# A change to a kernel

A Trainium2 kernel in Tile. Each change is traced through the code before it is run; then its result is given, and at the end why.

## The inputs

From the reference program:

~~~python
D_MODEL = 2048
BATCH = 1
SEQ = 512
DEPTH = 1
D_HGRN = D_MODEL // 2
HGRN_HEAD_DIM = 128
HGRN_HEADS = D_HGRN // HGRN_HEAD_DIM
D_CONV = D_MODEL - D_HGRN
D_MIX = D_HGRN + D_CONV
CONV_WIDTH = 3
CHUNK = 64
D_FF = -(-8 * D_MODEL // (3 * 256)) * 256
EPS = 1e-6
SPLIT_SIZES = (D_HGRN, D_HGRN, D_HGRN, D_HGRN, D_HGRN, D_CONV, D_CONV, D_CONV)
D_IN_PROJ = sum(SPLIT_SIZES)
SPLIT_OFFSETS = [int(o) for o in np.cumsum(SPLIT_SIZES)[:-1]]
kernel_name = "bidir_hgrn2_shortconv_hybrid"
_drawn_inputs = setup_inputs
def setup_inputs(seed: int = 0) -> dict:
    key = jax.random.key(seed)
    ks = jax.random.split(key, 12)
    f32 = jnp.float32
    nrm = lambda k, shape, fan_in: jax.random.normal(k, shape, f32) * (fan_in ** -0.5)
    return {
        "x": jax.random.normal(ks[0], (BATCH, SEQ, D_MODEL), f32),
        "attn_norm_w": 1.0 + 0.02 * jax.random.normal(ks[1], (DEPTH, D_MODEL), f32),
        "w_in": nrm(ks[2], (DEPTH, D_MODEL, D_IN_PROJ), D_MODEL),
        "lb_fwd": 0.1 * jax.random.normal(ks[3], (DEPTH, D_HGRN), f32),
        "lb_bwd": 0.1 * jax.random.normal(ks[4], (DEPTH, D_HGRN), f32),
        "hgrn_norm_w": 1.0 + 0.02 * jax.random.normal(ks[5], (DEPTH, D_HGRN), f32),
        "conv_w": nrm(ks[6], (DEPTH, CONV_WIDTH, D_CONV), CONV_WIDTH),
        "w_out": nrm(ks[7], (DEPTH, D_MIX, D_MODEL), D_MIX),
        "ffn_norm_w": 1.0 + 0.02 * jax.random.normal(ks[8], (DEPTH, D_MODEL), f32),
        "w_gate_up": nrm(ks[9], (DEPTH, D_MODEL, 2 * D_FF), D_MODEL),
        "w_down": nrm(ks[10], (DEPTH, D_FF, D_MODEL), D_FF),
        "final_norm_w": 1.0 + 0.02 * jax.random.normal(ks[11], (D_MODEL,), f32),
    }
def setup_inputs(seed=0):
    import zlib
    import numpy as np
    out = dict(_drawn_inputs(seed))
    spreads = {}
    factors = {'hgrn_norm_w': 7.588, 'ffn_norm_w': 4.744, 'final_norm_w': 2.903}
    for name, (base, spread) in spreads.items():
        noise = np.random.default_rng([zlib.crc32(name.encode()), seed]).standard_normal(out[name].shape)
        drawn = base * np.exp(spread * noise) if base else spread * noise
        out[name] = __import__('jax').numpy.asarray(drawn.astype(out[name].dtype))
    for name, factor in factors.items():
        out[name] = (out[name] * factor).astype(out[name].dtype)
    return out
~~~

## The kernel

This version passes the check below. Parts that the changes do not touch are left out, as marked.

~~~python
import math
from contextlib import ExitStack
import concourse.bass as bass
import concourse.tile as tile
from concourse import mybir
F32 = mybir.dt.float32
F32R = mybir.dt.float32r
I32 = mybir.dt.int32
AF = mybir.ActivationFunctionType
ALU = mybir.AluOpType
PSUM = bass.MemoryType.PSUM
DRAM = bass.MemoryType.DRAM
P = 128
T = 512
DM = 2048
KT = DM // P
# ... lines 17 to 26 left out
CG = 3
DFF = 5632
FT = DFF // P
EPS = 1e-6
H = T // 2
QW = 8 * P
NJ = [8, 8, 6]
# ... lines 34 to 41 stand in the diff
def vap(t, off, dims):
    a = t[:]
    return bass.AP(a.tensor, a.offset + off, [list(a.ap[0])] + [list(d) for d in dims])
class K:
    def __init__(self, ctx, tc):
        self.tc, self.nc, self.ctx = tc, tc.nc, ctx
        self.n = 0
        self.const = self.pool(ctx, "const", 1)
        self.wp = self.pool(ctx, "wp", 3)
        self.dp = self.pool(ctx, "dp", 1, DRAM)
    def pool(self, ctx, name, bufs, space=None, **kw):
        if space is not None:
            kw["space"] = space
        return ctx.enter_context(self.tc.tile_pool(name=name, bufs=bufs, **kw))
    def nm(self, s):
        self.n += 1
        return f"{s}_{self.n}"
    def slot(self, dt=F32, pool=None):
        return (pool or self.tp).tile([P, T], dt, tag="s", name=self.nm("s"))
    def pair(self):
        return self.tp.tile([P, 2, 2, H], F32, tag="d", name=self.nm("d"), bufs=DPF)
    def bank(self, tag):
        return self.ps.tile([P, T], F32, tag=tag, name=self.nm(tag), bufs=self.banks[tag])
# ... lines 65 to 111 left out
    def sub(self, out, a, b):
        self.nc.vector.tensor_tensor(out=out, in0=a, in1=b, op=ALU.subtract)
    def add(self, out, a, b):
        self.nc.vector.tensor_tensor(out=out, in0=a, in1=b, op=ALU.add)
    def mul(self, out, a, b):
        self.nc.vector.tensor_tensor(out=out, in0=a, in1=b, op=ALU.mult)
    def split(self, hi, lo, src):
        self.nc.scalar.copy(hi, src)
        self.sub(lo, src, hi.bitcast(F32))
    def split_scaled(self, hi, lo, src, w):
        self.nc.scalar.activation(hi, src, AF.Copy, scale=w)
        self.nc.vector.scalar_tensor_tensor(out=lo, in0=src, scalar=w, in1=hi.bitcast(F32),
                                            op0=ALU.mult, op1=ALU.subtract)
    def hl(self, src, w=None, pool=None):
        pool = pool or self.sp
        hi, lo = self.slot(F32R, pool), self.slot(F32R, pool)
        if w is None:
            self.split(hi, lo, src)
        else:
            self.split_scaled(hi, lo, src, w)
        return hi, lo
    def load(self, dram, n=DM, pieces=1):
        raw = self.wp.tile([P, DM], F32, tag="raw", name=self.nm("raw"), bufs=RAWB)
        c = n // pieces
        for i in range(pieces):
            s = slice(i * c, (i + 1) * c)
            self.nc.sync.dma_start(out=raw[:, s], in_=dram[:, s])
        return raw
    def wsplit(self, src, n=QW, pieces=1):
        hi = self.wp.tile([P, QW], F32R, tag="hi", name=self.nm("hi"), bufs=HLB)
        lo = self.wp.tile([P, QW], F32R, tag="lo", name=self.nm("lo"), bufs=HLB)
        c = n // pieces
        for i in range(pieces):
            s = slice(i * c, (i + 1) * c)
            self.split(hi[:, s], lo[:, s], src[:, s])
        return hi, lo
    def weights(self, dram, n=DM, pieces=1):
        raw = self.load(dram, n, pieces)
        p = max(1, pieces * QW // n)
        return [self.wsplit(raw[:, c:min(c + QW, n)], min(QW, n - c), p) for c in range(0, n, QW)]
    def mm3(self, out, ahi, alo, bhi, blo, start, stop, **kw):
        mm = self.nc.tensor.matmul
        mm(out, ahi, bhi, start=start, stop=False, **kw)
        mm(out, ahi, blo, start=False, stop=False, **kw)
        mm(out, alo, bhi, start=False, stop=stop, **kw)
# ... lines 157 to 163 stand in the diff
            if tick:
                tick()
        return ps
    def rstd_steps(self, sq, n, tn=T, plus=None, keep=None, over=None, fill=lambda n: None):
        nc = self.nc
        g = tn // P
        ps = self.bank("m")
        sqs = sq if isinstance(sq, list) else [sq]
        for i in range(g):
            for m, s in enumerate(sqs):
                nc.tensor.matmul(ps[:, i:i + 1], s[:, i * P:(i + 1) * P], self.ones[:, 0:1],
                                 start=m == 0, stop=m == len(sqs) - 1)
        ms = self.const.tile([P, 4], F32, tag="rs_ms", name=self.nm("ms"), bufs=2)
        fill(3)
        if keep is not None:
            nc.vector.tensor_copy(out=keep, in_=ps[:, :g])
        if plus is not None:
            self.add(ms, ps[:, :g], plus)
        nc.vector.tensor_scalar(out=ms[:, :g], in0=ps[:, :g] if plus is None else ms,
                                scalar1=1.0 / n, scalar2=EPS, op0=ALU.mult, op1=ALU.add)
        rc = self.const.tile([P, 4], F32, tag="rs_rc", name=self.nm("rc"), bufs=2)
        nc.gpsimd.tensor_tensor(out=rc[:, :g], in0=ms[:, :g], in1=self.mhalf[:, :g], op=ALU.pow)
        if over is not None:
            nc.vector.reciprocal(out=ms[:, :g], in_=over[:, :g])
            self.mul(rc[:, :g], rc[:, :g], ms[:, :g])
        fill(2)
        diag = self.slot()
        nc.vector.tensor_tensor(
            out=vap(diag, 0, [[P, g], [1, P]]), in0=vap(self.ident, 0, [[0, g], [1, P]]),
            in1=vap(rc, 0, [[1, g], [0, P]]), op=ALU.mult)
# ... lines 194 to 197 left out
    def stationary(self, Kt, B):
        kc = self.slot()
        self.nc.scalar.copy(vap(kc, 0, [[2 * B, T // (2 * B)], [B, 2], [1, B]]),
                            vap(Kt, 0, [[2 * B, T // (2 * B)], [T + B, 2], [1, B]]))
        return kc
    def recurrence(self, q, Kt, T1, V, res):
        nc = self.nc
        rp = self.rp
        Qt = rp.tile([P, 2, T], F32, tag="Q", name=self.nm("Q"))
        self.mul(Qt[:, 0, :], q, T1[:, 1, :])
# ... lines 208 to 223 left out
        for lb in range(9):
            B = 1 << lb
            if B < P:
                ps = self.bank("r")
# ... lines 228 to 231 left out
            elif B == P:
                ps = self.bank("r")
                for g in range(4):
                    d = g % 2
                    t = g ^ 1
                    nc.tensor.matmul(ps[:, g * P:(g + 1) * P], Kt[:, d, g * P:(g + 1) * P],
                                     Qt[:, 1 - d, t * P:(t + 1) * P], start=True, stop=True)
            else:
                for d in range(2):
                    ps = self.bank("r")
                    tq = 256 * (1 - d)
                    for j in range(2):
                        s = 2 * d + j
                        nc.tensor.matmul(ps[:, j * 256:(j + 1) * 256],
                                         Kt[:, d, s * P:(s + 1) * P],
                                         Qt[:, 1 - d, tq:tq + 256], start=True, stop=True)
                    nc.scalar.copy(A[:, 2 * d:2 * d + 2, tq:tq + 256],
                                   vap(ps, 0, [[256, 2], [1, 256]]))
                break
            np_ = T // (2 * B)
            kap = vap(Kt, 0, [[T + B, 2], [2 * B, np_], [1, B]])
            self.mul(kap, kap, vap(Tl, 1, [[n - 1, 2], [2, np_], [0, B]]))
            if 2 * B < P:
                kc = self.stationary(Kt, 2 * B)
            qb = vap(Qt, 0, [[2 * B, np_], [1, B]])
            self.mul(qb, qb, vap(Tl, n + 1, [[2, np_], [0, B]]))
            qf = vap(Qt, T + B, [[2 * B, np_], [1, B]])
            self.mul(qf, qf, vap(Tl, 0, [[2, np_], [0, B]]))
            if B < P:
                Tn = rp.tile([P, 2, n // 2], F32, tag=f"T{n // 2}", name=self.nm("T"))
                self.mul(Tn, vap(Tl, 0, [[n, 2], [2, n // 2]]), vap(Tl, 1, [[n, 2], [2, n // 2]]))
                Tl, n = Tn, n // 2
                nc.vector.copy_predicated(Ad, vap(self.masks, lb * P, [[0, 4], [1, P]]),
                                          vap(ps, 0, [[P, 4], [1, P]]))
            else:
                nc.scalar.copy(vap(A, P, [[1280, 2], [384, 2], [1, P]]),
                               vap(ps, 0, [[256, 2], [128, 2], [1, P]]))
# ... lines 269 to 271 left out
        for s in range(4):
            nc.tensor.matmul(po, V(s), A[:, s, :], start=(s == 0), stop=(s == 3))
        res.append(po)
def body(tc, xT, small, wi, wp, wo, wg, wd, out):
# ... lines 276 to 284 stand in the diff
        fd = k.dp.tile([4, 8, P, T], F32, name="fd")
        md = k.dp.tile([KT, P, T], F32, name="md")
        gd = k.dp.tile([NH, P, T], F32, name="gd")
        zd = k.dp.tile([3, P, T], F32, name="zd")
# ... lines 289 to 291 left out
        E = mybir.EngineType
        by_hand = {E.PE, E.DVE, E.Activation}
        k.R = k.slot(pool=k.sp)
        k.rk = k.const.tile([P, 4], F32, name="rk")
# ... lines 296 to 302 stand in the diff
        h = heads(k, ctx, hT, ws, zs, wi, wp, gd, qd, vd, md)
        with tc.manual_schedule(engines=by_hand):
# ... lines 305 to 313 stand in the diff
    nc = k.nc
    col = lambda i: k.sm[:, i:i + 1]
    neg = k.const.tile([P, 8], F32, name="neg")
    nc.vector.tensor_scalar_mul(out=neg, in0=k.sm[:, C_ATT + 8:C_ATT + 16], scalar1=-1.0)
    hT, F = {}, {}
    order = [j + 4 * i for i in (0, 2, 1, 3) for j in range(4)]
    def forms(j, xa, xb):
        w = col(C_ATT + 8 + j)
        stt = nc.vector.scalar_tensor_tensor
        b11, b12, b21, b22 = xa[:, :H], xa[:, H:], xb[:, :H], xb[:, H:]
        nc.scalar.activation(xa, xa, AF.Copy, scale=col(C_ATT + j))
        yield
        k.sub(b11, b12, b11)
        stt(out=b22, in0=b22, scalar=neg[:, j:j + 1], in1=b11, op0=ALU.mult, op1=ALU.add)
        stt(out=b21, in0=b21, scalar=w, in1=b22, op0=ALU.mult, op1=ALU.add)
        yield
        todo = []
# ... lines 331 to 337 stand in the diff
            k.sub(*t)
    later = []
    def work(n):
        for _ in range(n):
            if later:
                if next(later[0], "end") == "end":
                    later.pop(0)
    raw = [[k.wp.tile([P, DM], F32, tag="raw", name=k.nm("raw"), bufs=RAWB) for _ in range(2)]
           for _ in range(2)]
# ... lines 347 to 367 stand in the diff
            k.add(k.ssum, k.ssum, before)
        before = sq
        work(WORK)
        e = slice((kt % 4) * 256, (kt % 4 + 1) * 256)
        for i in range(2):
            for t in range(4):
                s = slice(t * P, (t + 1) * P)
                k.mm3(pss[i][t][:, :256], hT[kt][0][:, s], hT[kt][1][:, s], w[i][0][:, e],
                      w[i][1][:, e], n == 0, n == KT - 1)
        if kt >= 8:
            later.append(forms(kt - 8, xs[kt - 8], xs[kt]))
    k.add(k.ssum, k.ssum, before)
    ws = k.weights(wp[0])
    held = []
    for i in range(2):
        for t in range(4):
# ... lines 384 to 387 left out
                nc.vector.tensor_copy(out=h, in_=pss[i][t][:, :256])
            else:
                nc.scalar.copy(h, pss[i][t][:, :256])
            held.append(h)
# ... lines 392 to 398 stand in the diff
    def rows():
        rc, pb = next(rs)
        nc.scalar.copy(k.R, pb)
        nc.vector.tensor_copy(out=k.rk, in_=rc)
        for n, h in enumerate(held):
            nc.scalar.activation(h, h, AF.Copy, scale=k.rk[:, n % 4:n % 4 + 1])
            nc.sync.dma_start(out=vd[n], in_=h)
    def store(i):
        z = k.slot()
# ... lines 408 to 413 stand in the diff
            ticks[10] = lambda: next(rs)
        if i == 1:
            ticks[2] = rows
            ticks[5] = lambda: store(0)
        if i < 2:
            ticks[3] = lambda: ws.extend(k.weights(wp[i + 1]))
        else:
            b12 = load_b12(k, xT)
            ticks[2] = lambda: store(1)
            for j in range(8):
# ... lines 424 to 433 stand in the diff
            yield
# ... lines 435 to 443 stand in the diff
    got = []
    for j in range(0, 8, 2):
        x = k.slot()
        k.nc.sync.dma_start(out=vap(x, 0, [[H, 2], [1, H]]),
# ... lines 448 to 457 left out
def stream(k, hT, F, rest, xT, wp, gd, qd, md, zd):
# ... lines 459 to 464 left out
    def silu(z, out):
# ... lines 466 to 468 left out
        k.mul(z, z, s)
        nc.sync.dma_start(out=out, in_=z)
    def taps(j, h):
        k.mul(u[j], u[j], h)
        yield
        y[j] = h
        yield from conv(k, j, u.pop(j), h)
    def gated(j, b):
        m = y.pop(j)
        k.mul(m, m, b)
# ... lines 479 to 484 left out
        else:
            nc.vector.tensor_copy(out=k.ssum, in_=b)
            first.append(j)
    make = []
    def unit(rows, done):
        kind = Proj if len(make) < 3 * CG + 2 + QS // 2 else LastProj
        make.append((lambda n=len(make): kind(k, [wp[r] for r in rows], F, n > 1),
                     lambda unit, p: unit.post(p, done)))
    for h in range(1, QS, 2):
        unit([3 * h, 3 * h + 3], lambda i, z, h=h: later.append(silu(z, qd[h + i])))
    for c in range(CG):
        js = 2 * c, 2 * c + 1
        unit([33 + 3 * j for j in js], lambda i, z, js=js: u.update({js[i]: z}))
        unit([34 + 3 * j for j in js], lambda i, z, js=js: later.append(taps(js[i], z)))
        unit([32 + 3 * j for j in js], lambda i, z, js=js: later.append(gated(js[i], z)))
        for g in [(0,), (1,), (2, 3)][c]:
            unit([24 + 2 * g + i for i in range(2)],
                 lambda i, z, g=g: later.append(silu(z, gd[2 * g + i])))
    s = Stream(k, make, [len(make) - 2], len(make) - 2)
    ws = []
    end = s.steps.index((len(make) - 1, 7))
    for i in s.run(L):
        for _ in range(2):
# ... lines 508 to 510 left out
        if later and i != end + 1:
            if next(later[0], "end") == "end":
                later.pop(0)
        if i == end - B12:
            b12 = load_b12(k, xT)
        if i == end + 1:
            for j in range(8):
                k.split_scaled(hT[j][0][:, H:], hT[j][1][:, H:], b12[j],
                               k.sm[:, C_ATT + j:C_ATT + j + 1])
            zs = []
            for n in range(3):
                zs.append(k.slot(pool=None if n else k.sp))
                nc.sync.dma_start(out=zs[n], in_=zd[n])
        if i in (len(s.steps) - 4, len(s.steps) - 2):
            if not ws:
                raw = k.load(wp[33 + 6 * CG])
            c = (1 - len(ws)) * QW
            ws.insert(0, k.wsplit(raw[:, c:c + QW]))
    while later:
        if next(later[0], "end") == "end":
            later.pop(0)
    return ws, zs
# ... lines 533 to 539 stand in the diff
    act = [(kt, hT[kt]) for kt in [*range(8, KT), *range(8)]]
    pending = []
    extra = []
    count = []
    def tick():
        if pending and next(pending[0], "end") == "end":
            pending.pop(0)
    def segment():
        done, n, lead = count
        count[0] += 1
        part = lambda i: PARTS * max(0, i - lead) // (n - lead)
        for _ in range(part(done + 1) - part(done)):
            tick()
        if extra and done % EXTRA == 0 and next(extra[0], "end") == "end":
            extra.pop(0)
    def values_mm(w):
        two = [k.bank("g") for _ in range(2)]
        outs = [two[t // 2][:, (t % 2) * 256:(t % 2 + 1) * 256] for t in range(4)]
        for i, (kt, t) in enumerate((kt, t) for t in range(4) for kt in range(KT)):
            hi, lo = w[kt // 4]
            e = slice((kt % 4) * 256, (kt % 4 + 1) * 256)
            s = slice(t * P, (t + 1) * P)
            k.mm3(outs[t], hT[kt][0][:, s], hT[kt][1][:, s], hi[:, e], lo[:, e],
                  kt == 0, kt == KT - 1)
# ... lines 564 to 566 left out
    def values(srcs):
        vs = []
        for t, src in enumerate(srcs):
            v = k.rp.tile([P, 256], F32, tag="v", name=k.nm("v"), bufs=8)
            nc.scalar.activation(v, src, AF.Copy, scale=rk[:, t:t + 1])
            vs.append(v)
# ... lines 573 to 575 left out
    def evac(ps, pool=None):
        z = k.slot(pool=pool)
        k.mul(z, ps, R)
# ... lines 579 to 584 left out
    mhl = []
    order = [*range(7), *range(8, 8 + 2 * CG), 7, *range(8 + 2 * CG, KT)]
    def again():
        i = order[len(mhl)]
        if i in mixed:
            m = mixed[i]
        else:
            m = k.slot()
            nc.gpsimd.dma_start(out=m, in_=md[i])
        mhl.append((i, k.hl(m, pool=k.hp if len(mhl) < 9 else None)))
    def keep_steps(i, m):
        sq = k.slot()
        nc.scalar.activation(sq, m, AF.Square)
        yield
        k.add(ssum, ssum, sq)
        if i in order[-2:]:
            mixed[i] = m
        else:
            nc.sync.dma_start(out=md[i], in_=m)
    def keep(i, m):
        for _ in keep_steps(i, m):
            pass
    def head_rest(h, q, Kt, T1):
# ... lines 608 to 613 left out
        nc.scalar.copy(o, res[0])
# ... lines 615 to 620 left out
        k.mul(o, o, r[1])
        nc.vector.scalar_tensor_tensor(out=o, in0=o, scalar=col(C_HN + h), in1=g,
                                       op0=ALU.mult, op1=ALU.mult)
        keep(h, o)
    V = {}
    def v(i):
        if i < 2:
            V[i] = []
            for t in range(4):
                V[i].append(k.rp.tile([P, 256], F32, tag="v", name=k.nm("v"), bufs=8))
# ... lines 631 to 634 left out
    def q(h):
        if 1 <= h <= QS:
            z = Q[h] = k.slot(pool=k.sp)
            nc.sync.dma_start(out=z, in_=qd[h])
            return
        z = Q[h] = proj(3 * h, k.sp)
# ... lines 641 to 643 left out
    def fb(h):
# ... lines 645 to 659 left out
        pending.append(head_rest(h, Q.pop(h), Kt, T1))
    def c(i):
        j = i // 3 + 2 * CG
        last = j == NCV - 1
        z = C[i % 3] = proj(32 + 3 * j + (i + 1) % 3, k.sp if i % 3 == 0 else None)
        if i % 3 == 1:
            extra.append(conv_rest(j, C[0], z, last))
        elif i % 3 == 2 and last:
            while extra:
                for _ in extra.pop(0):
                    pass
    def conv_rest(j, u, h, last):
        k.mul(u, u, h)
        yield
        y = k.slot(pool=k.sp if last else None)
# ... lines 675 to 678 left out
        k.mul(y, y, C.pop(2))
# ... lines 680 to 693 left out
    for n, window in enumerate(windows):
# ... lines 695 to 699 left out
                                                     [[P, P], [P * P, 7], [1, P]]))
            k.masks = masks
            yield
        if n == 8:
# ... lines 704 to 710 stand in the diff
        again()
    yield mhl
def out_proj(k, xT, mhl, wo, x1d, fd):
    nc = k.nc
    F = {}
    spilled = ["t1", "t2", "b22", "t3"]
    def form(name, j, src):
        p = [p for p in FORMS if FORMS[p] == name][0]
        if p in PLAIN[0]:
            nc.sync.dma_start(out=fd[spilled.index(name), j, :, :H], in_=src)
            return
        f = k.slot(F32R, k.sp)
        k.split(f[:, :H], f[:, H:], src)
# ... lines 724 to 730 stand in the diff
    total = None
    for i in range(KT):
        j = i // 2
        e = j + 8 * (i % 2)
        ws = k.weights(wo[e])
        xs = k.slot()
        nc.sync.dma_start(out=xs, in_=xT[e])
        ps = k.gemm(ws, mhl)
        x1 = k.slot()
        k.add(x1, ps, xs)
        nc.sync.dma_start(out=x1d[e], in_=x1)
        if i == 0:
# ... lines 743 to 749 stand in the diff
            k.add(total, total, xs)
        x = k.slot()
        nc.vector.scalar_tensor_tensor(out=x, in0=x1, scalar=k.sm[:, C_FFN + e:C_FFN + e + 1],
                                       in1=S, op0=ALU.mult, op1=ALU.mult)
        X[i % 2] = x
        if i % 2:
            b11, b12 = X[0][:, :H], X[0][:, H:]
            b21, b22 = X[1][:, :H], X[1][:, H:]
            form("b11", j, b11)
            form("b21", j, b21)
            form("b22", j, b22)
            k.sub(b11, b12, b11)
            form("t1", j, b11)
            k.sub(b12, b22, b12)
            form("t3", j, b12)
            k.sub(b22, b11, b22)
            form("t2", j, b22)
            k.add(b21, b21, b22)
            form("t4", j, b21)
    return F, k.rstd_steps(total, DM, over=rc)
ORDER = (1, 2, 4, 5, 6, 3, 7)
FORMS = {1: "b11", 2: "b21", 4: "t4", 5: "t1", 6: "t2", 3: "b22", 7: "t3"}
class Unit:
    def __init__(self, k, rows, F, dma=False, nj=8):
        self.k, self.rows, self.F, self.dma, self.nj = k, rows, F, dma, nj
    def load(self, row):
        n = self.nj * P
# ... lines 777 to 783 left out
    def sum(self, out, a):
        pool = self.k.nc.gpsimd
        if self.dma:
            pool.dma_start(out=out, in_=a, accum_op=ALU.add)
# ... lines 788 to 801 left out
    def wsplit(self, p):
        k, n = self.k, self.nj * P
        self.sums(p)
        src = getattr(self, {1: "a11", 2: "a12", 4: "a22", 5: "a21", 6: "a11", 3: "a12", 7: "a22"}[p])
        hi = k.wp.tile([P, QW], F32R, tag="hi", name=k.nm("hi"), bufs=HLB)[:, :n]
        k.nc.scalar.copy(hi, src)
        yield
        lo = k.wp.tile([P, QW], F32R, tag="lo", name=k.nm("lo"), bufs=HLB)[:, :n]
        k.sub(lo, src, hi.bitcast(F32))
        yield hi, lo
    def product(self, p, w):
# ... lines 813 to 818 left out
        ps = getattr(self, bank)
        for j in range(self.nj):
            s = slice(j * P, (j + 1) * P)
            bh, bl = self.F[FORMS[p], j][:2]
            k.mm3(ps[:, :H], w[0][:, s], w[1][:, s], bh, bl, start and j == 0,
                  stop and j == self.nj - 1, skip_group_check=True)
    def post(self, p):
        k = self.k
        copy = k.nc.scalar.copy
        if p == 1:
            self.g, self.v = k.slot(), k.slot()
        g, v = self.g, self.v
        if p == 1:
            copy(g[:, :H], self.b[:, :H])
        elif p == 2:
            k.add(g[:, :H], g[:, :H], self.a[:, :H])
        elif p == 5:
            copy(v[:, :H], self.d[:, :H])
        elif p == 6:
            copy(g[:, H:], self.b[:, :H])
        elif p == 3:
            k.add(g[:, H:], g[:, H:], self.d[:, :H])
            self.s = k.slot()
        elif p == 7:
            copy(v[:, H:], self.b[:, :H])
    def lower(self):
        k, s, v = self.k, self.s, self.v
# ... lines 846 to 862 stand in the diff
        mm = k.nc.tensor.matmul
        bank = {1: "b", 2: "a", 3: "d", 4: "e", 5: "d", 6: "b", 7: "b"}[p]
        start, stop = p in (1, 2, 4, 5), p in (2, 3, 4, 7)
        if start:
            setattr(self, bank, k.bank("g" if bank in "bd" else "r"))
# ... lines 868 to 876 stand in the diff
        copy = k.nc.scalar.copy
        two = lambda ps: vap(ps, 0, [[H, 2], [1, H]])
        if p == 1:
            self.G = k.pair()
            copy(self.G[:, 0], two(self.b))
        elif p == 2:
            k.add(self.G[:, 0], self.G[:, 0], two(self.a))
        elif p == 5:
            self.W = k.pair()
            copy(self.W[:, 1], two(self.d))
        elif p == 6:
            copy(self.G[:, 1], two(self.b))
        elif p == 3:
            G = self.G
# ... lines 891 to 901 stand in the diff
        k, g = self.k, self.g
        if p == 3:
            k.mul(g, g, rho)
            k.nc.scalar.activation(self.s, g, AF.Sigmoid)
        elif p == 7:
            k.mul(g, g, rho)
# ... lines 908 to 919 stand in the diff
        copy = k.nc.scalar.copy
        if p == 1:
            self.v = k.slot()[:, :H]
            copy(y[0][:, :H], self.b[:, :H])
        elif p == 2:
            k.add(y[0][:, :H], y[0][:, :H], self.a[:, :H])
        elif p == 4:
            k.add(y[1][:, :H], x[1][:, :H], self.e[:, :H])
        elif p == 5:
            copy(self.v, self.d[:, :H])
        elif p == 6:
            copy(y[0][:, H:], self.b[:, :H])
            k.add(self.v, self.v, x[1][:, H:])
        elif p == 3:
            k.add(y[0][:, H:], y[0][:, H:], self.d[:, :H])
            k.add(y[0], y[0], x[0])
            done(y[0], slice(0, T))
        elif p == 7:
            k.add(y[1][:, H:], self.v, self.b[:, :H])
            k.add(y[1][:, :H], y[1][:, :H], self.b[:, :H])
            done(y[1], slice(0, T))
class Final(Last):
    order = (1, 2, 4, 6, 7, 5, 3)
    def sums(self, p):
        k = self.k
        if p == 4:
            k.sub(self.a11, self.a11, self.a21)
        elif p == 6:
            self.sum(self.a12, self.a11)
            k.add(self.a22, self.a22, self.a11)
    def post(self, p, x, y, done):
        k = self.k
        copy = k.nc.scalar.copy
        lo, hi = slice(0, H), slice(H, T)
        if p == 1:
            copy(y[0][:, lo], self.b[:, :H])
            k.add(x[0][:, lo], x[0][:, lo], y[0][:, lo])
        elif p == 2:
            k.add(y[0][:, lo], x[0][:, lo], self.a[:, :H])
            done(y[0], lo)
        elif p == 4:
            k.add(x[1][:, lo], x[1][:, lo], self.e[:, :H])
        elif p == 6:
            k.add(x[0][:, hi], x[0][:, hi], self.b[:, :H])
        elif p == 7:
            k.add(y[1][:, lo], x[1][:, lo], self.b[:, :H])
            done(y[1], lo)
            k.add(x[1][:, hi], x[1][:, hi], self.b[:, :H])
        elif p == 5:
            k.add(y[1][:, hi], x[1][:, hi], self.d[:, :H])
            done(y[1], hi)
        elif p == 3:
            k.add(y[0][:, hi], x[0][:, hi], self.d[:, :H])
            done(y[0], hi)
class LastProj(Proj):
# ... lines 975 to 995 stand in the diff
        self.units, self.splits, self.ws = {}, {}, {}
        steps = self.steps = []
        rest = []
        n = 0
        while n < len(make):
# ... lines 1001 to 1013 left out
    def load(self, n, row):
        if row == 0:
            self.units[n] = self.make[n][0]()
        self.units[n].load(row)
    def wsplit(self, i):
        if 0 < i <= len(self.steps):
            n, p = self.steps[i - 1]
            self.ws[i - 1] = next(self.splits.pop(i - 1))
            if p in (3, 7) and n < len(self.make) - 2:
# ... lines 1023 to 1029 left out
    def post(self, i):
        n, p = self.steps[i]
        self.make[n][1](self.units[n], p)
    def run(self, L):
        for i in range(L):
            self.wsplit(i)
        for i, (n, p) in enumerate(self.steps):
# ... lines 1037 to 1042 left out
def ffn(k, F, fd, rsteps, wg, wd, hfd, x1d, out):
# ... lines 1044 to 1048 left out
    rho = []
    def form(b, j, name, src, op=None, *ab):
# ... lines 1051 to 1053 left out
        if list(FORMS)[i] in PLAIN[1 + b]:
# ... lines 1055 to 1061 left out
    def forms(b, j, h0, h1):
        b11, b12, b21, b22 = h0[:, :H], h0[:, H:], h1[:, :H], h1[:, H:]
        before = None
# ... lines 1065 to 1074 left out
    def done(n):
        def put(g):
            if n % 2 == 0:
                first.append(g)
            else:
                later.append(forms(n // 16, (n % 16) // 2, first.pop(), g))
        return put
# ... lines 1082 to 1085 left out
    def square(t, e, c):
# ... lines 1087 to 1092 left out
        if late:
            sums.append(sq)
        elif sums:
            k.add(sums[0][:, c], sums[0][:, c], sq)
        else:
            sums.append(sq)
    def finish(c, end):
# ... lines 1100 to 1102 left out
        _, pb = next(rs)
        if not end:
            R = k.slot()[:, :H]
            nc.scalar.copy(R, pb[:, :H])
        yield
        for d in range(8):
            o = k.slot(pool=k.sp)
            for i in range(2):
                e = d + 8 * i
                r = pb[:, :H] if end else R
                half = o[:, i * H:(i + 1) * H]
                if e in gained:
                    k.mul(half, y[d][i][:, c], r)
# ... lines 1116 to 1118 left out
                if i:
                    (nc.scalar if d % 2 else nc.sync).dma_start(
                        out=bass.AP(out.tensor, out.offset + d * P * T + c.start,
                                    [[T, P], [8 * P * T, 2], [1, H]]),
                        in_=vap(o, 0, [[H, 2], [1, H]]))
                yield
    def fill(n):
        for _ in range(n):
# ... lines 1127 to 1129 left out
    F = [F, {}, {}, {}]
    make = []
    for n in range(FT):
        f = order[n]
        make.append((lambda f=f, n=n: GateUp(k, (wg[f], wg[FT + f]), F[0], n > 3),
                     lambda u, p, n=n: u.post(p, rho[0] if rho else None, done(n))))
# ... lines 1136 to 1142 stand in the diff
        kind = Last if d < 6 else Final
        make.append((lambda d=d, kind=kind: kind(k, (wd[d, :, c], wd[d + 8, :, c]), F[3], d > 1, NJ[2]),
                     lambda u, p, d=d: u.post(p, x[d], y[d], lambda t, c: later.append(
                             square(t, d + 8 * (t is y[d][1]), c)))))
    ends = [FT - 1, FT + 7, FT + 15]
    zipped = [0] + [n for e in ends for n in (e - 1, e + 1)] + [len(make) - 2]
# ... lines 1149 to 1155 stand in the diff
                nc.sync.dma_start(out=x[d][i], in_=x1d[d + 8 * i])
    s = Stream(k, make, zipped, len(make) - 2, begin)
    steps = s.steps
    def work():
        if later:
            if next(later[0], "end") == "end":
                later.pop(0)
    wait = []
    plain = []
    halves = []
# ... lines 1166 to 1172 stand in the diff
                nc.sync.dma_start(out=f[:, H:].bitcast(F32), in_=src[:, :H])
# ... lines 1174 to 1180 stand in the diff
            k.sub(f[:, H:], f[:, H:].bitcast(F32), f[:, :H].bitcast(F32))
        while plain and plain[0][0] <= i and len(halves) < PRATE:
            f = plain.pop(0)[1]
            nc.scalar.copy(f[:, :H], f[:, H:].bitcast(F32))
            halves.append(f)
# ... lines 1186 to 1188 left out
    for i in s.run(L):
        n, p = steps[i]
        if i:
            while wait and wait[0][0] < i:
                reload(*wait.pop(0)[1:], i - 1)
# ... lines 1194 to 1196 left out
        if i == len(steps) - 3:
            while later:
                work()
            f = finish(slice(0, H), False)
            next(f)
            fin.append(f)
        elif i > len(steps) - 3:
            while later:
                work()
            late.append(i)
            fill(FILLS[len(late) - 1])
        if i == 2:
# ... lines 1209 to 1215 stand in the diff
    while later:
        work()
    end = finish(slice(H, T), True)
    next(end)
    fill(FILLS[2])
    next(end)
    fill(KT)
    for _ in end:
        pass
    assert not wait
def layout(x, attn_norm_w, w_in, lb_fwd, lb_bwd, hgrn_norm_w, conv_w, w_out, ffn_norm_w,
# ... lines 1227 to 1235 left out
    win = w_in.reshape(KT, P, 64, P)
    order = [t for h in range(NH) for t in (h, 8 + h, 16 + h)] + [*range(32, 40)]
    order += [t for j in range(NCV) for t in (40 + j, 48 + j, 56 + j)]
    wp = win[:, :, order, :].transpose(2, 1, 0, 3).reshape(56, P, DM)
    wi = w_in[:, 3072:4096].reshape(2, 8, P, 4, 256).transpose(3, 0, 2, 1, 4).reshape(4, 2, P, DM)
    return {
        "xT": c(x[0].T).reshape(KT, P, T),
# ... lines 1243 to 1245 left out
        "wo": c(w_out.reshape(KT, P, KT, P).transpose(2, 1, 0, 3).reshape(KT, P, DM)),
        "wg": c(wgu.reshape(KT, P, 2 * FT, P).transpose(2, 1, 0, 3).reshape(2 * FT, P, DM)),
        "wd": c(wdn.reshape(FT, P, KT, P).transpose(2, 1, 0, 3).reshape(KT, P, DFF)),
    }
def kernel(**inputs):
# ... lines 1251 to 1256 left out
    args = [nc.dram_tensor(n, a.shape, mybir.dt.from_np(a.dtype), kind="ExternalInput").ap()
            for n, a in arrays.items()]
    args.append(nc.dram_tensor("outT", (KT, P, T), F32, kind="ExternalOutput").ap())
# ... lines 1260 to 1264 left out
~~~

## The check

Each version is built for the chip and then run in the instruction-level simulator with its race detector on. The run must end, and the outputs must be finite and agree with the reference within bounds. A version can fail by a data race, a semaphore race, a deadlock, NaN or inf, wrong values, a read of memory that it has not written, or a refusal by the build. The simulator fills memory that was never written with NaN and refuses most reads of bytes that still belong to an earlier tile. Tile gives a tile its slot at its first write; tiles of one tag take their slots in the order in which the code first writes them, while other ready work may be reordered; a deadlock over slots is found when the kernel is built.

## Change 1, to the kernel above

~~~diff
--- before.py
+++ after.py
@@ -34,8 +34,7 @@
 PDELAY, PRATE = 4, 4
 PLAIN = [(), (1, 2, 4), (), ()]
 RAWB, HLB = 4, 5
-SPN, TPN, HPN = 39, 9, 19
-TPF, DPF = 8, 4
+SPN, S7N, TPN, DPF, HPN = 32, 7, 8, 4, 19
 RING = 2048
 C_ATT, C_LBF, C_LBB, C_HN, C_CV, C_FFN, C_FIN = 0, 16, 24, 32, 40, 64, 80
 NSM = 96
@@ -157,7 +156,7 @@
     def gemm(self, ws, act, tick=None):
         ps = self.bank("g")
         n = len(act)
-        for i, (k, (ah, al)) in enumerate(act):
+        for i, (k, (ah, al, *_)) in enumerate(act):
             hi, lo = ws[k // 8]
             s = slice((k % 8) * P, (k % 8 + 1) * P)
             self.mm3(ps, hi[:, s], lo[:, s], ah, al, i == 0, i == n - 1)
@@ -276,9 +275,10 @@
     with ExitStack() as ctx:
         k = K(ctx, tc)
         k.constants(small)
-        k.sp = k.pool(ctx, "sp", SPN)
-        tctx = ctx.enter_context(ExitStack())
-        k.tp = k.pool(tctx, "tp", TPN, side="right")
+        k.s7 = k.sp = k.pool(ctx, "s7", S7N)
+        k.tp = k.pool(ctx, "tp", TPN)
+        xctx = ctx.enter_context(ExitStack())
+        k.xp = k.pool(xctx, "xp", KT)
         k.ps = k.pool(ctx, "ps", 1, PSUM)
         k.banks = {"g": 4, "r": 3, "m": 1}
         x1d = k.dp.tile([KT, P, T], F32, name="x1d")
@@ -296,7 +296,7 @@
         k.xsum = k.const.tile([P, 4], F32, name="xsum")
         k.ssum = k.slot(pool=k.sp)
         with ExitStack() as hctx:
-            k.hp = k.pool(hctx, "hp0", HPN)
+            k.hp = k.pool(hctx, "hp0", HPN, side="right")
             with tc.manual_schedule(engines=by_hand):
                 hT, F, rest = start(k, xT, wi, wp, vd, zd)
                 ws, zs = stream(k, hT, F, rest, xT, wp, gd, qd, md, zd)
@@ -305,9 +305,9 @@
             next(h)
         with tc.manual_schedule(engines={E.PE}):
             mhl, = h
+        xctx.close()
+        k.sp = k.pool(xctx, "sp", SPN, reuse_waits="tile")
         forms, rho = out_proj(k, xT, mhl, wo, x1d, fd)
-        tctx.close()
-        k.tp = k.pool(tctx, "tf", TPF, side="right", reuse_waits="tile")
         with tc.manual_schedule(engines=by_hand):
             ffn(k, forms, fd, rho, wg, wd, hfd, x1d, out)
 def start(k, xT, wi, wp, vd, zd):
@@ -331,7 +331,7 @@
         for i, (name, src) in enumerate((("t1", b11), ("t2", b22), ("t4", b21))):
             f = k.slot(F32R, k.sp if 3 * j + i < 5 else k.hp)
             nc.scalar.copy(f[:, :H], src)
-            F[name, j] = f[:, :H], f[:, H:]
+            F[name, j] = f[:, :H], f[:, H:], vap(f, 0, [[H, 2], [1, H]])
             todo.append((f[:, H:], src, f[:, :H].bitcast(F32)))
         yield
         for t in todo:
@@ -347,21 +347,29 @@
     pss = [[k.bank(t) for t in "gggg"], [k.bank(t) for t in "rrrm"]]
     xs = {}
     for n, kt in enumerate(order):
-        x = xs[kt] = k.slot(pool=k.hp if kt % 8 < 6 else None)
+        if kt % 8 < 6:
+            x = k.slot(pool=k.hp)
+        else:
+            if kt % 8 == 6:
+                d = k.pair()
+            x = vap(d, (kt % 2) * T, [[1, T]])
+        xs[kt] = x
         nc.sync.dma_start(out=x, in_=xT[kt])
         if kt % 2 == 0:
             j = kt // 2
             s = slice((j % 4) * T, (j % 4 + 1) * T)
-            d = slice((j % 2) * T, (j % 2 + 1) * T)
+            e = slice((j % 2) * T, (j % 2 + 1) * T)
             for i in range(2):
                 nc.sync.dma_start(out=raw[i][j // 4][:, s], in_=wi[i, j // 4, :, s])
         if kt % 4 == 0:
             w = [[k.wp.tile([P, QW], F32R, tag=t, name=k.nm(t), bufs=HLB) for t in ("hi", "lo")]
                  for _ in range(2)]
-        hT[kt] = k.hl(x, col(C_ATT + kt))
+        t = k.xp.tile([P, 2, T], F32R, tag="x", name=k.nm("x"))
+        hT[kt] = t[:, 0], t[:, 1], t
+        k.split_scaled(t[:, 0], t[:, 1], x, col(C_ATT + kt))
         if kt % 2 == 0:
             for i in range(2):
-                k.split(w[i][0][:, d], w[i][1][:, d], raw[i][j // 4][:, s])
+                k.split(w[i][0][:, e], w[i][1][:, e], raw[i][j // 4][:, s])
         sq = k.slot() if n else k.ssum
         nc.scalar.activation(sq, x, AF.Square)
         if n > 1:
@@ -392,7 +400,7 @@
     act = [(kt, hT[kt]) for kt in range(KT)]
     rs = k.rstd_steps(k.ssum, DM, keep=k.xsum)
     def t3(j, x):
-        h, l = [a[:, H:].bitcast(F32) for a in hT[j + 8]]
+        h, l = [a[:, H:].bitcast(F32) for a in hT[j + 8][:2]]
         nc.vector.scalar_tensor_tensor(out=x, in0=x, scalar=col(C_ATT + j), in1=h,
                                        op0=ALU.mult, op1=ALU.subtract)
         k.sub(x, l, x)
@@ -408,6 +416,7 @@
         k.mul(z, zs[i], k.R)
         nc.sync.dma_start(out=zd[i], in_=z)
     zs = []
+    lo, hi = slice(0, H), slice(H, T)
     for i in range(3):
         ticks = [lambda: work(WORK2)] * KT
         if i == 0:
@@ -424,10 +433,8 @@
                 ticks[8 + j] = lambda j=j: t3(j, b12[j])
         zs.append(k.gemm([ws.pop(0) for _ in range(2)], act, tick=lambda: ticks.pop(0)()))
     for j in range(8):
-        F["b11", j] = [a[:, :H] for a in hT[j]]
-        F["b21", j] = [a[:, :H] for a in hT[j + 8]]
-        F["b22", j] = [a[:, H:] for a in hT[j + 8]]
-        F["t3", j] = [a[:, H:] for a in hT[j]]
+        for name, kt, c in (("b11", j, lo), ("b21", j + 8, lo), ("b22", j + 8, hi), ("t3", j, hi)):
+            F[name, j] = *[a[:, c] for a in hT[kt][:2]], hT[kt][2][:, :, c]
     def rest():
         while later:
             work(1)
@@ -435,9 +442,9 @@
         store(2)
         yield
         for j in range(8):
-            hi, lo = F["t3", j]
-            nc.scalar.copy(hi, b12[j])
-            k.sub(lo, b12[j], hi.bitcast(F32))
+            h, l, _ = F["t3", j]
+            nc.scalar.copy(h, b12[j])
+            k.sub(l, b12[j], h.bitcast(F32))
             yield
     return hT, F, rest()
 def load_b12(k, xT):
@@ -533,7 +540,7 @@
 def heads(k, ctx, hT, w0, z0, wi, wp, gd, qd, vd, md):
     nc = k.nc
     rctx = ExitStack()
-    k.rp = k.pool(rctx, "rp", 1, reuse_waits="tile")
+    k.rp = k.pool(rctx, "rp", 1, side="right", reuse_waits="tile")
     masks = k.rp.tile([P, 7, P], I32, name="masks")
     col = lambda i: k.sm[:, i:i + 1]
     R, rk, ssum = k.R, k.rk, k.ssum
@@ -704,7 +711,7 @@
             while pending:
                 tick()
             rctx.close()
-            k.hp = k.pool(ctx, "hp", HPN, reuse_waits="tile")
+            k.hp = k.pool(ctx, "hp", HPN, side="right", reuse_waits="tile")
             for _ in range(9):
                 again()
     while len(mhl) < KT:
@@ -724,7 +731,7 @@
         if name in spilled:
             nc.sync.dma_start(out=fd[spilled.index(name), j], in_=f.bitcast(F32))
         else:
-            F[name, j] = (f[:, :H], f[:, H:], f)
+            F[name, j] = (f[:, :H], f[:, H:], vap(f, 0, [[H, 2], [1, H]]))
     steps = k.rstd_steps(k.ssum, DM, plus=k.xsum)
     next(steps)
     X = {}
@@ -743,7 +750,7 @@
             total = k.slot()
             nc.scalar.activation(total, x1, AF.Square)
             rc, pb = next(steps)
-            S = k.slot(pool=k.sp)
+            S = k.slot(pool=k.s7)
             nc.scalar.copy(S, pb)
         else:
             nc.scalar.activation(xs, x1, AF.Square)
@@ -846,17 +853,6 @@
         k.add(s[:, H:], v[:, H:], v[:, :H])
         k.add(s[:, :H], v[:, H:], self.e[:, :H])
         return s
-class Proj(Unit):
-    def post(self, p, done):
-        super().post(p)
-        k = self.k
-        if p == 3:
-            k.mul(self.g, self.g, k.R)
-            done(0, self.g)
-        elif p == 7:
-            s = self.lower()
-            k.mul(s, s, k.R)
-            done(1, s)
 class Wide(Unit):
     def product(self, p, w):
         k = self.k
@@ -868,9 +864,10 @@
         ps = getattr(self, bank)
         for j in range(self.nj):
             s = slice(j * P, (j + 1) * P)
-            f = self.F[FORMS[p], j][2]
-            mm(ps, w[0][:, s], f, start=start and j == 0, stop=False, skip_group_check=True)
-            mm(ps[:, H:], w[1][:, s], f[:, :H], start=False, stop=stop and j == self.nj - 1,
+            bh, _, f = self.F[FORMS[p], j]
+            mm(vap(ps, 0, [[H, 2], [1, H]]), w[0][:, s], f, start=start and j == 0, stop=False,
+               skip_group_check=True)
+            mm(ps[:, H:], w[1][:, s], bh, start=False, stop=stop and j == self.nj - 1,
                skip_group_check=True)
     def post(self, p):
         k = self.k
@@ -891,11 +888,24 @@
             k.add(G[:, 1], G[:, 1], two(self.d))
             k.add(G[:, :, 0], G[:, :, 0], G[:, :, 1])
         elif p == 7:
-            W = self.W
-            copy(W[:, 0], two(self.b))
-            k.add(W[:, 1], W[:, 1], W[:, 0])
-            k.add(W[:, 0], W[:, 0], two(self.e))
-            k.add(W[:, :, 0], W[:, :, 0], W[:, :, 1])
+            copy(self.W[:, 0], two(self.b))
+            self.lower()
+    def lower(self):
+        k, W = self.k, self.W
+        k.add(W[:, 1], W[:, 1], W[:, 0])
+        k.add(W[:, 0], W[:, 0], vap(self.e, 0, [[H, 2], [1, H]]))
+        k.add(W[:, :, 0], W[:, :, 0], W[:, :, 1])
+class Proj(Wide):
+    def post(self, p, done):
+        super().post(p)
+        if p in (3, 7):
+            self.scaled(p // 7, done)
+    def scaled(self, i, done):
+        k = self.k
+        z = k.slot()
+        two = lambda t: vap(t, 0, [[H, 2], [1, H]])
+        k.mul(two(z), (self.G, self.W)[i][:, :, 0], two(k.R))
+        done(i, z)
 class GateUp(Unit):
     def post(self, p, rho, done):
         super().post(p)
@@ -908,12 +918,12 @@
             k.mul(g, g, self.s)
             k.mul(g, g, self.lower())
             done(g)
-class Down(Wide):
+class Down(Unit):
     def post(self, p, add0, add1):
         super().post(p)
         if p == 7:
-            for out, t in ((add0, self.G), (add1, self.W)):
-                self.k.nc.gpsimd.dma_start(out=out, in_=t[:, :, 0], accum_op=ALU.add)
+            for out, t in ((add0, self.g), (add1, self.lower())):
+                self.k.nc.gpsimd.dma_start(out=out, in_=t, accum_op=ALU.add)
 class Last(Unit):
     def post(self, p, x, y, done):
         k = self.k
@@ -975,21 +985,19 @@
     order = Final.order
     sums = Final.sums
     def post(self, p, done):
-        k = self.k
-        if p == 5:
-            k.nc.scalar.copy(self.v[:, :H], self.d[:, :H])
-            self.s = k.slot()
-            s = self.lower()
-            k.mul(s, s, k.R)
-            done(1, s)
-        elif p == 7:
-            k.nc.scalar.copy(self.v[:, H:], self.b[:, :H])
-        elif p == 3:
-            k.add(self.g[:, H:], self.g[:, H:], self.d[:, :H])
-            k.mul(self.g, self.g, k.R)
-            done(0, self.g)
+        copy = self.k.nc.scalar.copy
+        two = lambda ps: vap(ps, 0, [[H, 2], [1, H]])
+        if p == 7:
+            self.W = self.k.pair()
+            copy(self.W[:, 0], two(self.b))
+        elif p == 5:
+            copy(self.W[:, 1], two(self.d))
+            self.lower()
+            self.scaled(1, done)
         else:
-            Unit.post(self, p)
+            Wide.post(self, p)
+            if p == 3:
+                self.scaled(0, done)
 class Stream:
     def __init__(self, k, make, zipped, last, begin=None):
         self.k, self.make, self.last, self.begin = k, make, last, begin
@@ -1136,7 +1144,7 @@
     for b in range(2):
         c = slice(b * DM, (b + 1) * DM)
         for d in range(8):
-            make.append((lambda b=b, c=c, d=d: Down(k, (wd[d, :, c], wd[d + 8, :, c]), F[1 + b], True),
+            make.append((lambda b=b, c=c, d=d: Down(k, (wd[d, :, c], wd[d + 8, :, c]), F[1 + b]),
                          lambda u, p, d=d: u.post(p, x1d[d], x1d[d + 8])))
     c = slice(2 * DM, DFF)
     for d in range(8):
@@ -1149,7 +1157,7 @@
     def begin(n, p):
         d = n - ends[2] - 1
         if d >= 0 and p == 1:
-            y[d] = [k.slot(pool=k.hp if d < 3 else k.sp if d < 7 or e == d else None)
+            y[d] = [k.slot(pool=k.hp if d < 3 else k.sp if d < 7 else k.s7 if e == d else None)
                     for e in (d, d + 8)]
             x[d] = [k.slot() for e in (d, d + 8)]
             for i in range(2):
@@ -1166,7 +1174,8 @@
     def reload(phase, p, step):
         nj = 8 if phase == 0 else NJ[phase - 1]
         for j in range(nj):
-            f = k.slot(F32R, pool=k.hp if p in (5, 6) or p == 3 and nj == 8 and j < HPN - 16 else k.sp)
+            mine = k.hp if p in (5, 6) or p == 3 and nj == 8 and j < HPN - 16 else k.s7 if p == 3 else k.sp
+            f = k.slot(F32R, pool=mine)
             i = list(FORMS).index(p)
             src = fd[i - 3, j] if phase == 0 else hfd[phase - 1, j, i]
             if p in PLAIN[phase]:
@@ -1174,7 +1183,7 @@
                 plain.append((step + PDELAY, f))
             else:
                 nc.sync.dma_start(out=f.bitcast(F32), in_=src)
-            F[phase][FORMS[p], j] = (f[:, :H], f[:, H:], f)
+            F[phase][FORMS[p], j] = (f[:, :H], f[:, H:], vap(f, 0, [[H, 2], [1, H]]))
     def splits_due(i):
         while halves:
             f = halves.pop(0)
@@ -1209,7 +1218,7 @@
             next(rsteps)
         if i == 5:
             _, pb = next(rsteps)
-            rho.append(k.slot(pool=k.sp))
+            rho.append(k.slot(pool=k.s7))
             nc.scalar.copy(rho[0], pb)
         if n in ends:
             wait.append((i + (2 if p in (5, 6, 3) else 0), ends.index(n) + 1, p))
~~~

### Trace

1. Hunks in order.
 - Constants: SPN 39 to 32, new S7N 7, TPN 9 to 8, TPF gone, HPN 19 and DPF 4 kept.
 - `gemm`: unpacks `(ah, al, *_)`.
 - `body`: `k.s7 = k.sp` with 7 slots, `tp` of 8, `xp` of 16 tiles in `xctx`; `hp0` moves to the right side.
 - After `mhl, = h`: `xctx.close()`, then a new `k.sp` of 32 slots; the `tf` pool goes.
 - `forms`, `start`, `t3`, `rest`: F gets a third entry, hT becomes `[P, 2, T]` tiles from `xp`, and the x loads for kt % 8 of 6 and 7 go into a `pair`.
 - `heads`: `rp` and `hp` on the right side.
 - `out_proj`: third F entry as `vap`, S from `k.s7`.
 - `Proj`/`LastProj` become Wide, `Down` becomes Unit without `dma`.
 - `ffn`: some y, some `reload` slots and rho come from `k.s7`.

2. Space. A "s" slot is 2 KiB, a pair 4 KiB, an xp tile 4 KiB, and wp is 4 × 8 + 5 × 4 × 2 = 72 KiB. First phase now: s7 14, tp 16 + 16, xp 64, hp0 38, wp 72, which is 225,280 bytes (220 KiB) plus const. The old ffn phase: sp 78, tf 16 + 16, hp 38, wp 72, also 225,280 plus const. The new ffn phase: 14 + 32 + 64 + 38 + 72 is the same again. Const is unchanged by the printed lines, so these phases need no more than the old peak. In `heads`, rp stands where hp0's 38 KiB stood. Its visible parts are masks 3.5, Q 4, v 8 and the halved T tiles about 4; A, Kt and T1 are declared on lines left out, so this total cannot be formed.

3. Pool nesting. Left: const, wp, s7, tp, xp. Right: hp0, then rp, then hp. At `xctx.close()` xp is the last left pool, because `ps` is PSUM and hp stands right. The new `sp` takes xp's place and closes after hp at the end. The order nests.

4. `start`, x loads. `order` is 0–3, 8–11, 4–7, 12–15. At kt = 6, `d = k.pair()` and offset 0; at kt = 7, offset 512; likewise 14 and 15. A pair holds 1024 floats, so each x has its own 512. The old name `d` for the weight slice became `e`, set under `kt % 2 == 0` and used in the `k.split` before `e` is set again for the matmul. Does `t`, now a tile, survive `for t in range(4)`? `hT[kt] = t[:, 0], t[:, 1], t` is bound, and split, before that loop. Closed.

5. F entries. `hT[kt][2][:, :, c]` is `[P, 2, H]` with a step of T: hi half, then lo half. Its writers are `split_scaled(t[:, 0], t[:, 1], ...)`, for t3 `rest` through `h, l, _ = F["t3", j]`, and at `i == end + 1` the `k.split_scaled(hT[j][0][:, H:], hT[j][1][:, H:], ...)` in `stream`, which are views of the same bytes. For `forms`, `vap(f, 0, [[H, 2], [1, H]])` covers `f[:, :H]` and `f[:, H:]`, both written. Unit.product takes `[:2]`, so three entries do not disturb it.

6. Wide.product. The first matmul writes 2 × 256 fp32, which is one 2 KiB bank, from a moving operand of 512 columns; both are within the limits. It places hi·bhi in the first half and hi·blo in the second; the second matmul adds lo·bhi to `ps[:, H:]`. Bank starts stay at p in (1, 2, 4, 5), at j = 0, and that start covers all 512 columns. `two(...)` and the add `W[:, :, 0] + W[:, :, 1]` join the halves. Each add has at most one PSUM input. The algebra is that of the old Down.

7. LastProj order is 1, 2, 4, 6, 7, 5, 3. At 7, `W[:, 0]` is copied from b; at 5, `W[:, 1]` from d, then `lower` reads both and e; e was made at 4. At 3, `Wide.post` adds d to `G[:, 1]`, which p = 6 wrote. All are written before reading. For `Down`, `Unit.post` fills g and v, and `self.lower()` returns s, made at p = 3; the DMA adds `[P, T]` into `x1d[d]`. Shapes agree. Losing `True` selects the other branch of `sum`, which is left out.

8. Slots of s7 in the first phase. R, ssum and the five forms with `3 * j + i < 5` are 7. The old pool held those 7 plus 32 hT halves, 39. This phase fits: the count of 7 comes from exactly this.

9. Who else takes `k.sp` before it is rebound? `k.sp` is s7 from the start of `body` until after `mhl, = h`. In `heads`: `Q[h]`, `proj(..., k.sp)`, `C[0]`, and `again`. The last is `mhl.append((i, k.hl(m, pool=k.hp if len(mhl) < 9 else None)))`, and `hl` begins `pool = pool or self.sp`. Does any of these 16 calls run after the rebinding? After `rctx.close()` nine calls run with `k.hp`: 18 of its 19 slots. Then `while len(mhl) < KT: again()` makes seven more inside the generator, before `yield mhl`. `mhl, = h` finishes before `xctx.close()` and before `k.sp = k.pool(xctx, "sp", SPN, ...)`. So the seven calls ask s7 for 14 slots.

10. Are those 14 needed at once? `out_proj` runs `ps = k.gemm(ws, mhl)` for each of 16 rows, and each gemm reads all 16 pairs into one bank. Every pair is last read in the gemm of i = 15, so no pair can be released before that gemm. ssum is also live: `k.rstd_steps(k.ssum, DM, plus=k.xsum)` reads it in `out_proj`. In the old code sp had 39 slots and hT's 32 came free as the projections ended, so 14 fitted.

11. Tracing s7 by hand. Take the best case, with R, Q and C slots all released: ssum 1, leaving 6. Call 10 takes hi and lo (3 used), call 11 (5), call 12 (7). Call 13's `self.split(hi, lo, src)` writes hi first through `nc.scalar.copy`, and needs an eighth slot. Could ssum's release help? It gives one slot, so seven hold only three and a half pairs; call 13's lo still has none. The oldest slots belong to calls 10 to 12 and are released by the last gemm. The first gemm needs call 13's pair in order to finish, and PE is kept in program order by `manual_schedule(engines={E.PE})` only for `heads`; reordering later gemms cannot help, since each of them reads call 13's pair as well.

12. Does another tile give way? xp's 64 KiB, where hT lay, belongs to another pool and cannot serve s7, and `sp` there comes only after the calls. `hp` has one slot left, but `pool` is None for `len(mhl)` of 9 and up. The cycle stands: call 13's write waits for a slot, its release waits for the last gemm, and that waits for call 13's write.

13. Remaining places. In `ffn`, mhl's s7 slots would be free, and rho, `reload` at p = 3 and y draw on them; this is not reached. `reload`'s `vap` entries and `two(k.R)` are legal views.

14. Weighing. The possible space shortage in rp cannot be shown. The slot cycle is certain on every schedule: 14 live slots against 7, from lines that are printed. The forecast is that the build finds a deadlock over the slots of s7, in the last calls of `again`.

Verdict before the run: it deadlocks (chance of passing: 4 in 100).

### Result

The version deadlocked.

~~~text
DeadlockException: Deadlock detected!
Tile raw_1188_7572 (needed by I-7573, InstDMACopy from kernel.py::137) is waiting for a slot of tag 'raw' of pool 'wp' (bufs=4); all of that tag's slots are held by raw_1138_7242, raw_1147_7310, raw_1163_7407, raw_1172_7475.
Tile hi_1141_7248 (needed by I-7250, InstTensorCopy from kernel.py::118) is waiting for a slot of tag 'hi' of pool 'wp' (bufs=5); all of that tag's slots are held by hi_1111_7075, hi_1113_7079, hi_1123_7147, hi_1125_7151, hi_1139_7244.
Tile s_1097_7038 (needed by I-7040, InstTensorCopy from kernel.py::118) is waiting for a slot of tag 's' of pool 's7' (bufs=7); all of that tag's slots are held by s_1084_6969, s_1088_7020, s_1089_7021, s_1091_7026, s_1092_7027, s_1094_7032, s_1095_7033.
If the tiles on a line above must be live at the same time, raise bufs= for their tag or give some of them another tag.
  line 1269, in kernel: with tile.TileContext(nc) as tc:
~~~

## Trying a fix

Steps 9 to 11 found this fault: s_1097, needed at kernel.py::118 in `split`, is call 13's hi, and the three number pairs among the seven s7 holders are calls 10 to 12. The waits on raw and hi likely follow from the gemms that cannot finish.

~~~diff
--- before.py
+++ after.py
@@ -278,6 +278,6 @@
         k.s7 = k.sp = k.pool(ctx, "s7", S7N)
         k.tp = k.pool(ctx, "tp", TPN)
-        xctx = ctx.enter_context(ExitStack())
-        k.xp = k.pool(xctx, "xp", KT)
+        k.xctx = ctx.enter_context(ExitStack())
+        k.xp = k.pool(k.xctx, "xp", KT)
         k.ps = k.pool(ctx, "ps", 1, PSUM)
         k.banks = {"g": 4, "r": 3, "m": 1}
@@ -306,6 +306,4 @@
         with tc.manual_schedule(engines={E.PE}):
             mhl, = h
-        xctx.close()
-        k.sp = k.pool(xctx, "sp", SPN, reuse_waits="tile")
         forms, rho = out_proj(k, xT, mhl, wo, x1d, fd)
         with tc.manual_schedule(engines=by_hand):
@@ -599,5 +597,5 @@
             m = k.slot()
             nc.gpsimd.dma_start(out=m, in_=md[i])
-        mhl.append((i, k.hl(m, pool=k.hp if len(mhl) < 9 else None)))
+        mhl.append((i, k.hl(m, pool=k.hp if len(mhl) < 9 else k.s7 if len(mhl) < 12 else k.sp)))
     def keep_steps(i, m):
         sq = k.slot()
@@ -715,4 +713,6 @@
             for _ in range(9):
                 again()
+    k.xctx.close()
+    k.sp = k.pool(k.xctx, "sp", SPN, reuse_waits="tile")
     while len(mhl) < KT:
         again()
~~~

Calls 10 to 12 take six s7 slots and calls 13 to 16 take eight of sp's 32, opened once the windows are done with hT. Before the last gemm `out_proj` keeps 21 forms, so sp holds 29 and has three for spilled ones; all seven pairs there would need 35. S must wait for ssum or the last conv slot, both freed before the gemms need S. The byte total is unchanged. Left-out users of xp or hidden faults in `ffn` remain the risk. Chance of passing: 78 in 100.

The patched version passed the check.

The run bears out the cause: the lines that differ take the last four pairs out of s7, and the deadlock is gone. A pass does not show the counts of 29 and 35, which come from the printed code. The patched version was not run on a chip. The patch cures the fault for the check and keeps the change's pool sizes. It gives up room in s7: three pairs stay there until the last gemm. "before the gemms need S" is false: no gemm reads S, only the `scalar_tensor_tensor` that writes `x`. That hT is done with before the loop rested partly on left-out lines.

## Why change 1 failed

Tiles that must all live until one common last reader need that many slots in the pool that is bound when they are requested; a pool opened under the same name later does not help them. The rule comes from the message and the slot counts. Before the change one `sp` of 39 slots served these calls, 32 of them freed by hT.

On a chip. The build stops while the instructions are being ordered, so no program exists and nothing reaches a chip.

The trace in hindsight. Steps 9 to 12 decided it. Step 9 is incomplete in naming the takers of `k.sp` as "`Q[h]`, `proj(..., k.sp)`, `C[0]`, and `again`": `conv_rest`'s `y` and `stream`'s `zs[0]` also take it. Step 10's "ssum is also live" and step 11's "ssum 1, leaving 6" are false at the point where the build stops: ssum is named early and no early name is among the holders. Its reader in `out_proj`, the matmuls of `rstd_steps`, comes before the gemms and waits for none of them. The seventh, `s_1084`, is likely the last `conv_rest` `y`, kept in `mixed` until the final calls. "seven hold only three and a half pairs" is right as a bound but leaves that tile out: three pairs and it fill the seven. Step 2's rp total rested on left-out lines; the patched version, which leaves rp as it is, passed.

To carry over. When a pool is split and its name is rebound later, list every tile still requested under the old binding. Against the smaller pool, count those that must be live together, whether for one common last reader or for a later one of their own.
